# A change to a kernel

A Trainium2 kernel in raw Bass. Each change is traced through the code before it is run; then its result is given, and at the end why.

## The inputs

From the reference program:

~~~python
D_MODEL = 2048
BATCH = 1
SEQ = 256
DEPTH = 2
GRID_W = 64
CTX_LEN = 256
N_MIXERS = 2
MIXER_MLA = 0
MIXER_FOURIER = 1
N_MLA_LAYERS = (DEPTH + 1) // 2
N_FNO_LAYERS = DEPTH // 2
N_HEADS = 16
Q_LORA = 512
KV_LORA = 512
QK_NOPE = 128
QK_ROPE = 64
V_DIM = 128
ROPE_BASE = 10000.0
Q_BLOCK = 128
SM_SCALE = (QK_NOPE + QK_ROPE) ** -0.5
FNO_GROUPS = 8
FNO_GROUP_DIM = D_MODEL // FNO_GROUPS
D_FF = 5632
CONV_W = 3
NORM_EPS = 1e-6
N_MOD = 6
kernel_name = "hybrid_mla_fnet_convffn_dit"
_drawn_inputs = setup_inputs
def setup_inputs(seed: int = 0) -> dict:
    key = jax.random.key(seed)
    ks = jax.random.split(key, 20)
    nrm = jax.random.normal
    f32 = jnp.float32
    D = D_MODEL
    return {
        "x": nrm(ks[0], (BATCH, SEQ, D), f32),
        "c": nrm(ks[1], (BATCH, D), f32),
        "ctx": nrm(ks[2], (BATCH, CTX_LEN, D), f32),
        "c_ctx": nrm(ks[3], (D,), f32),
        "ada_w": nrm(ks[4], (DEPTH, D, N_MOD * D), f32) * D ** -0.5,
        "ada_b": nrm(ks[5], (DEPTH, N_MOD * D), f32) * 0.02,
        "norm1_g": 1.0 + 0.02 * nrm(ks[6], (DEPTH, D), f32),
        "norm2_g": 1.0 + 0.02 * nrm(ks[7], (DEPTH, D), f32),
        "mla_w_dqkv": nrm(ks[8], (N_MLA_LAYERS, D, Q_LORA + KV_LORA + QK_ROPE), f32) * D ** -0.5,
        "mla_q_norm_g": 1.0 + 0.02 * nrm(ks[9], (N_MLA_LAYERS, Q_LORA), f32),
        "mla_kv_norm_g": 1.0 + 0.02 * nrm(ks[10], (N_MLA_LAYERS, KV_LORA), f32),
        "mla_w_uq": nrm(ks[11], (N_MLA_LAYERS, Q_LORA, N_HEADS * (QK_NOPE + QK_ROPE)), f32) * Q_LORA ** -0.5,
        "mla_w_ukv": nrm(ks[12], (N_MLA_LAYERS, KV_LORA, N_HEADS * (QK_NOPE + V_DIM)), f32) * KV_LORA ** -0.5,
        "mla_w_o": nrm(ks[13], (N_MLA_LAYERS, N_HEADS * V_DIM, D), f32) * (N_HEADS * V_DIM) ** -0.5,
        "fno_w": nrm(ks[14], (N_FNO_LAYERS, D, D), f32) * D ** -0.5,
        "ffn_w_up": nrm(ks[15], (DEPTH, D, 2 * D_FF), f32) * D ** -0.5,
        "ffn_conv_w": nrm(ks[16], (DEPTH, CONV_W, 2 * D_FF), f32) * CONV_W ** -0.5,
        "ffn_conv_b": nrm(ks[17], (DEPTH, 2 * D_FF), f32) * 0.02,
        "ffn_w_down": nrm(ks[18], (DEPTH, D_FF, D), f32) * D_FF ** -0.5,
        "final_norm_g": 1.0 + 0.02 * nrm(ks[19], (D,), f32),
    }
def setup_inputs(seed=0):
    import zlib
    import numpy as np
    out = dict(_drawn_inputs(seed))
    spreads = {}
    factors = {'norm1_g': 6.941,
     'norm2_g': 2.841,
     'mla_q_norm_g': 8.0,
     'mla_kv_norm_g': 8.0,
     'ffn_conv_b': 3.589,
     'final_norm_g': 2.922}
    for name, (base, spread) in spreads.items():
        noise = np.random.default_rng([zlib.crc32(name.encode()), seed]).standard_normal(out[name].shape)
        drawn = base * np.exp(spread * noise) if base else spread * noise
        out[name] = __import__('jax').numpy.asarray(drawn.astype(out[name].dtype))
    for name, factor in factors.items():
        out[name] = (out[name] * factor).astype(out[name].dtype)
    return out
~~~

## The kernel

This version passes the check below. Parts that the changes do not touch are left out, as marked.

~~~python
from contextlib import ExitStack
import numpy as np
import concourse.bass as bass
from concourse import mybir
P = 128
D = 2048
KT = D // P
SEQ = 256
NTOK = 2 * SEQ
HEADS = 16
LORA = 512
LT = LORA // P
ROPE = 64
VD = 128
SM_SCALE = (128 + ROPE) ** -0.5
EPS = 1e-6
D_FF = 5632
FT = D_FF // P
PARTS = (32, 12)
UNIT = P
CH = 8 * UNIT
# ... lines 22 to 27 stand in the diff
TABLE_C = 2 * FREQS + 6
TABLE_S, TABLE_MS = TABLE_C + SEQ, TABLE_C + 2 * SEQ
DFT = TABLE_C + 3 * SEQ + 8
QUARTERS = 4
QK = KT // QUARTERS
MODS_EARLY = 2 * QUARTERS
N_EARLY = QUARTERS * KT
C_KR = 4 * QUARTERS
C_HEAD = C_KR + 2
N_HEAD = 2 * HEADS
C_WO = C_HEAD + N_HEAD
C_FFN0 = C_WO + 2 * KT
N_FFN = FT * 4 + FT * KT // 8
C_FNO = C_FFN0 + N_FFN
C_FFN1 = C_FNO + 2 * KT
N_CHUNKS = C_FFN1 + N_FFN
SH1, SC1, G1, SH2, SC2, G2 = range(6)
ADA_BLOCKS = [(G1, 1), (SC2, 1), (SH2, 1), (G2, 2), (6 + SC1, 2), (6 + SH2, 1), (6 + SC2, 1), (6 + G2, 1)]
B_DQKV, B_HEADS, B_WO, B_UP0, B_DOWN0, B_PART0, B_FNO, B_UP1 = range(8)
ADA_AT = [0]
for _first, _n in ADA_BLOCKS:
    ADA_AT.append(ADA_AT[-1] + KT * _n)
N_ADA = ADA_AT[-1]
def backbone(nc, xT, ctxT, cond, ada_late, ada_b, gains, lat_gains, early_w, weights, conv, consts, rope,
             dft, outT):
    f32, f32r = mybir.dt.float32, mybir.dt.float32r
    ALU, ACT, AX = mybir.AluOpType, mybir.ActivationFunctionType, mybir.AxisListType
    es = ExitStack()
    with es:
# ... lines 57 to 60 left out
        def at(name, shape, dtype, offset):
            return nc.alloc_sbuf_tensor_at(name, shape, dtype, offset=base + offset)
        def place(name, shape, dtype=f32):
            offset = cursor[0]
            cursor[0] += -(-4 * int(np.prod(shape[1:])) // 32) * 32
            assert cursor[0] <= room - 64, (name, cursor[0], room)
            return at(name, shape, dtype, offset)
# ... lines 68 to 71 left out
        h_pre = at("h_pre", [P, KT, SEQ], f32, h_at)
# ... lines 73 to 75 left out
        ada = place("ada", [P, ARING, D])
# ... lines 77 to 79 left out
        acc0 = place("acc0", [P, D])
# ... lines 81 to 85 left out
        cq_sq = at("cq_sq", [P, LT, SEQ], f32, rs_at + 4 * NTOK)
# ... lines 87 to 109 left out
        ckv = at("ckv", [P, LT, NTOK], f32, o)
        cq_hi = place("cq_hi", [P, LT, SEQ], f32r)
        o = cursor[0]
        cq_lo = place("cq_lo", [P, LT, SEQ], f32r)
        cq = at("cq", [P, LT, SEQ], f32, o)
        kr_hi = place("kr_hi", [P, 2, NTOK], f32r)
        kr_mix = place("kr_mix", [P, 2, NTOK], f32r)
        heads_at = cursor[0]
        qn_hi = place("qn_hi", [P, 2, SEQ], f32r)
        qn_lo = place("qn_lo", [P, 2, SEQ], f32r)
        kn_hi = place("kn_hi", [P, 2, NTOK], f32r)
        kn_lo = place("kn_lo", [P, 2, NTOK], f32r)
        v_hi = place("v_hi", [P, 2, 4, 2 * VD], f32r)
        v_lo = place("v_lo", [P, 2, 4, 2 * VD], f32r)
        qr_hi = place("qr_hi", [P, 2, SEQ], f32r)
        qr_mix = place("qr_mix", [P, 2, 2, SEQ], f32r)
        pt_at = cursor[0]
        pt_hi = place("pt_hi", [P, 4, SEQ], f32r)
        pt_lo = place("pt_lo", [P, 4, SEQ], f32r)
        rope_s = place("rope_s", [P, 2 * SEQ + P + 4])
        cos, sin, rot = rope_s[:, 0:SEQ], rope_s[:, SEQ:2 * SEQ], rope_s[:, 2 * SEQ:2 * SEQ + P]
        pairing = rope_s[:, 2 * SEQ + P:]
        early_rows = at("early_rows", [P, 2, 512], f32, phase_at)
        kv_sq = at("kv_sq", [P, LT, NTOK], f32, phase_at)
        early = [at("early0", [P, RING, CH], f32, ada_at), at("early1", [P, RING, CH], f32, phase_at + 4096)]
        silu_z = at("silu_z", [P, KT, 32], f32, sqt_at)
        hc_hi = at("hc_hi", [P, KT, SEQ], f32r, heads_at)
# ... lines 137 to 142 stand in the diff
        prob = at("prob", [P, 2, NTOK], f32, rs_at)
        qraw = at("qraw", [P, SEQ], f32, sqt_at)
        tq = at("tq", [P, SEQ], f32, sqt_at + 4 * SEQ)
        cursor[0] = phase_at
        a_hi = place("a_hi", [P, PARTS[0], SEQ], f32r)
        a_lo = place("a_lo", [P, PARTS[0], SEQ], f32r)
        cv = place("cv", [P, 2, 2, SEQ])
        ga = at("ga", [P, SEQ], f32, rs_at + 12 * SEQ)
        acc1 = place("acc1", [P, D])
        cursor[0] = phase_at
        cursor[0] += 64
        ab_hi = place("ab_hi", [P, 2, 2, AB], f32r)
        ab_lo = place("ab_lo", [P, 2, 2, AB], f32r)
        assert cursor[0] <= phase_at + 4 * PARTS[1] * SEQ
        cursor[0] = phase_at + 4 * PARTS[1] * SEQ
        dft_hi = place("dft_hi", [P, 2, DFT], f32r)
        o = cursor[0]
        dft_lo = place("dft_lo", [P, 2, DFT], f32r)
        dft_s = at("dft_s", [P, 2, DFT], f32, o)
        assert cursor[0] <= phase_at + 4 * PARTS[0] * SEQ
        cursor[0] = phase_at + 4 * PARTS[0] * SEQ
        f_hi = place("f_hi", [P, KT, SEQ], f32r)
        f_lo = place("f_lo", [P, KT, SEQ], f32r)
        bank = [es.enter_context(nc.psum_tensor(f"bank{i}", [P, 512], f32)) for i in range(8)]
        sem = lambda name: es.enter_context(nc.semaphore(name))
        raw_in = [sem(f"raw_in{s}") for s in range(RING)]
        ada_in = [sem(f"ada_in{s}") for s in range(ARING)]
        early_in = [sem(f"early_in{s}") for s in range(EARLY_RING)]
        x_in, ctx_in = [[sem(f"{n}_in{r}") for r in range(4)] for n in ("x", "ctx")]
        cond_in, const_in, small_in, conv_in, dft_in = (
            sem(n) for n in ("cond_in", "const_in", "small_in", "conv_in", "dft_in"))
        stored = sem("stored")
        hi_done, lo_done, chunk_used = sem("hi_done"), sem("lo_done"), sem("chunk_used")
        silu_c_done, silu_zero, silu_ready, ada_used, early_used = (
            sem("silu_c_done"), sem("silu_zero"), sem("silu_ready"), sem("ada_used"), sem("early_used"))
        rows_out, rows_turned = sem("rows_out"), sem("rows_turned")
        ada_rows, ada_turned = sem("ada_rows"), sem("ada_turned")
        acc_cleared, ada_summed, mod_done, scl_done = (
            sem("acc_cleared"), sem("ada_summed"), sem("mod_done"), sem("scl_done"))
        sq_done, sqt_done, norm_summed, var_done, std_done, rstd_done = (
            sem(n) for n in ("sq_done", "sqt_done", "norm_summed", "var_done", "std_done", "rstd_done"))
        sq0_done, lat_sq, lat_done, xr_done = sem("sq0_done"), sem("lat_sq"), sem("lat_done"), sem("xr_done")
        eps_set = sem("eps_set")
        pre_done, h_hi_done, h_ready = sem("pre_done"), sem("h_hi_done"), sem("h_ready")
        lat_pre, lat_hi, lat_ready = sem("lat_pre"), sem("lat_hi"), sem("lat_ready")
        kr_taken, kr_rot, kr_step, kr_hi_done, kr_ready, kr_zero = (
            sem("kr_taken"), sem("kr_rot"), sem("kr_step"), sem("kr_hi_done"), sem("kr_ready"), sem("kr_zero"))
        tile_done, tile_taken, y_done, y_free = sem("tile_done"), sem("tile_taken"), sem("y_done"), sem("y_free")
        v_done, v_hi_done, v_taken, kn_done, kn_hi_done, kn_taken, q0_done, qn_hi_done, qn_taken = (
            sem(n) for n in ("v_done", "v_hi_done", "v_taken", "kn_done", "kn_hi_done", "kn_taken", "q0_done", "qn_hi_done",
                             "qn_taken"))
        rq_taken, cos_done, rot_done, sin_done, rope_done, qr_hi_done, qr_moved, qr_ready = (
            sem(n) for n in ("rq_taken", "cos_done", "rot_done", "sin_done", "rope_done", "qr_hi_done",
                             "qr_moved", "qr_ready"))
        s_done, negmax_done, exp_done, rinv_done, prob_done = (
            sem(n) for n in ("s_done", "negmax_done", "exp_done", "rinv_done", "prob_done"))
        t_done, pt_hi_done, pt_ready, o_done, o_hi_done, o_taken = (
            sem(n) for n in ("t_done", "pt_hi_done", "pt_ready", "o_done", "o_hi_done", "o_taken"))
        wide_done, mid_done, left_done, silu_done, gated, a_hi_done, a_ready = (
            sem(n) for n in ("wide_done", "mid_done", "left_done", "silu_done", "gated", "a_hi_done", "a_ready"))
        dft_hi_done, dft_ready, ab_done, ab_hi_done, ab_ready, f_hi_done = (
            sem(n) for n in ("dft_hi_done", "dft_ready", "ab_done", "ab_hi_done", "ab_ready", "f_hi_done"))
        T_UP0, T_DFT = 4, 4 + 2 * FT
        T_UP1 = T_DFT + KT
        Y_WO, Y_FFN0 = 0, KT
        Y_FNO, Y_FFN1 = Y_FFN0 + 2 * KT, Y_FFN0 + 3 * KT
        NRM_KV, NRM_Q, NRM_L0F, NRM_L1, NRM_L1F, NRM_OUT = 2, 3, 4, 5, 6, 7
        H_L0F, H_L1, H_L1F, H_OUT = 32, 48, 64, 80
        SQ_ADDS = KT - 2
        FOURIER_AT = (5, 9, 13)
        WIDE_HI, WIDE_LO = (1, 3, 6, 9, 11, 13), (2, 5, 8, 11, 13, 16)
        PART_ADA = (0, 1, 4, 5)
        SPREAD = ((1, 5), (6, 10), (11, 16))
        MOD_G2 = (MODS_EARLY + 4, MODS_EARLY + 8)
        def one(ap):
            return ap.rearrange("p o n -> p (o n)")
        def row(t, i):
            return one(t[:, bass.ds(i, 1), :])
        def early_slot(a):
            return early[a // RING % 2][:, a % RING, :]
        def cq_bank(t):
# ... lines 224 to 229 stand in the diff
            return head_chunk(2 * j - 2) + 1 if j else C_HEAD
        def rope_chunk(j):
            return head_chunk(2 * j - 1) if j else C_HEAD + 1
        def kq_chunk(m):
            return head_chunk(m - 1) + (m - 1) % 2 if m else C_HEAD + 2
        B_K, B_Q, B_V, B_R = 0, 1, (2, 0), 2
        ROWS_BANK = [7] * len(ADA_BLOCKS)
        ROWS_BANK[B_HEADS] = 5
        block = es.enter_context(nc.Block())
        @block.sync
        def _(sp):
            def load_chunk(c, slot):
                sp.dma_start(raw[:, slot, :], one(weights[bass.ds(c, 1), :, :].rearrange("o p n -> p o n")))\
                    .then_inc(raw_in[slot], 16)
            def load_early(a):
                sp.dma_start(early_slot(a), early_w[a, :, :]).then_inc(early_in[a % EARLY_RING], 16)
            def follow_split(c, slot):
                if isinstance(c, int) and c + RING >= N_CHUNKS:
                    return
                sp.wait_ge(lo_done, c + 1)
                load_chunk(c + RING, slot)
            def follow_ada(a, slot):
                if isinstance(a, int) and a + ARING >= N_ADA:
                    return
                sp.wait_ge(ada_used, a + 1)
                sp.dma_start(ada[:, slot, :], one(ada_late[bass.ds(a + ARING, 1), :, :].rearrange("o p n -> p o n")))\
                    .then_inc(ada_in[slot], 16)
            sp.dma_start(cond_s[:, :, :], cond).then_inc(cond_in, 16)
            sp.dma_start(const_s[:, :, :], consts).then_inc(const_in, 16)
            for r in range(4):
                ks = slice(QK * r, QK * r + QK)
                sp.dma_start(ctx_s[:, ks, :], ctxT[:, ks, :]).then_inc(ctx_in[r], 16)
            for r in range(4):
                ks = slice(QK * r, QK * r + QK)
                sp.dma_start(x[:, ks, :], xT[:, ks, :]).then_inc(x_in[r], 16)
            for a in range(EARLY_RING):
                load_early(a)
            sp.dma_start(gain_s[:, :, :], gains).then_inc(small_in, 16)
            sp.dma_start(lgain_s[:, :, :], lat_gains).then_inc(small_in, 16)
            sp.dma_start(bias_s[:, :, :], ada_b).then_inc(small_in, 16)
            sp.dma_start(rope_s[:, :], rope).then_inc(small_in, 16)
            for a in range(EARLY_RING, N_EARLY):
                sp.wait_ge(early_used, a - EARLY_RING + 1)
                load_early(a)
                g, i = a // KT, a % KT - 12
                if g and i >= 0:
                    follow_split(4 * g + i - RING, i)
                elif i == 3:
                    for c in range(RING):
                        load_chunk(c, c)
            follow_split(C_KR - RING, 0)
            follow_split(C_KR - RING + 1, 1)
# ... lines 282 to 300 stand in the diff
            sp.dma_start(conv_s[:, :, :], conv[0]).then_inc(conv_in, 16)
            def square(c0, b, first=0):
                with sp.Fori(first, KT // 2 - 1) as i:
                    for t in range(2):
                        follow_ada(ADA_AT[b] + 2 * i + t, t)
                        for e in range(2):
                            follow_split(c0 + 4 * i + 2 * t + 4 + e, (c0 + 2 * t + e) % RING)
                for t in range(2):
                    follow_ada(ADA_AT[b] + KT - 2 + t, t)
                for c in range(c0 + 2 * KT, c0 + 2 * KT + 4):
                    follow_split(c, c % RING)
            def ffn(c0, layer):
                def up(c, a, turned=0, extra=False):
                    for s in range(2):
                        if a is not None:
                            follow_ada(a + s, (s + turned) % ARING)
                        for e in range(4):
                            if extra and s and e == 3:
                                follow_ada(a + 2, turned)
                            follow_split(c + 4 * s + 4 + e, (c0 + e) % RING)
                up(c0, None)
                b = B_UP1 if layer else B_UP0
                if layer == 0:
                    for late, (first, last) in enumerate(SPREAD):
                        with sp.Fori(first, last) as i:
                            up(c0 + 8 * i, ADA_AT[b] + 2 * (i - 1) + late, late % 2)
                        if late < 2:
                            up(c0 + 8 * last, ADA_AT[b] + 2 * (last - 1) + late, late, extra=True)
                else:
                    with sp.Fori(1, 8) as i:
                        up(c0 + 8 * i, ADA_AT[b] + 2 * (i - 1))
                    up(c0 + 64, ADA_AT[b] + 14)
                    with sp.Fori(9, 16) as i:
                        up(c0 + 8 * i, None)
                c1 = c0 + 4 * PARTS[0]
                with sp.Fori(0, 8) as i:
                    for t in range(2):
                        if layer == 0:
                            for e in range(2):
                                follow_ada(ADA_AT[B_DOWN0] + 4 * i + 2 * t + e, e)
                        for e in range(4):
                            follow_split(c1 + 8 * i + 4 * t + 4 + e, (c1 + e) % RING)
                c2 = c1 + 2 * PARTS[0]
                with sp.Fori(0, PARTS[1] // 2) as i:
                    up(c2 + 8 * i, ADA_AT[B_PART0] + 2 * i if layer == 0 else None)
                c3 = c2 + 4 * PARTS[1]
                if layer == 0:
                    sp.wait_ge(chunk_used, c2)
                    sp.dma_start(dft_s[:, :, :], dft).then_inc(dft_in, 16)
                for t in range(8):
                    if layer == 0 and t in PART_ADA:
                        a = PART_ADA.index(t)
                        follow_ada(ADA_AT[B_PART0] + 12 + a, a % ARING)
                    for c in range(c3 + 3 * t + 4, c3 + 3 * t + 7):
                        follow_split(c, c % RING)
            follow_ada(ADA_AT[B_WO], 0)
            for c in range(C_WO + 4, C_WO + 8):
                follow_split(c, c % RING)
            follow_ada(ADA_AT[B_WO] + 1, 1)
            square(C_WO, B_WO, first=1)
            ffn(C_FFN0, 0)
            sp.wait_ge(tile_taken, T_DFT)
            sp.dma_start(conv_s[:, :, :], conv[1]).then_inc(conv_in, 16)
            square(C_FNO, B_FNO)
            ffn(C_FFN1, 1)
            for q in range(4):
                sp.wait_ge(pre_done, H_OUT + 4 * (q + 1))
                sp.dma_start(outT[:, 4 * q:4 * q + 4, :], h_pre[:, 4 * q:4 * q + 4, :]).then_inc(stored, 16)
            sp.wait_ge(stored, 64)
        @block.gpsimd
        def _(pool):
            def residual_squares(round_, after):
# ... lines 373 to 376 left out
                for m in range(1, SQ_ADDS):
                    pool.wait_ge(sqt_done, t0 + m + 1)
                    pool.wait_ge(sq_done, a0 + m)
                    pool.tensor_tensor(sq[:, 0:SEQ], sq[:, 0:SEQ], sqt[:, m % 2, :], ALU.add).then_inc(sq_done, 1)
            def clear(b, accs):
                pool.wait_ge(ada_summed, b)
                for acc in accs:
                    pool.memset(acc[:, :], 0.0).then_inc(acc_cleared, 1)
            residual_squares(0, (o_taken, 1 + HEADS))
# ... lines 386 to 391 left out
        def _(act):
            def split(c, rounds):
                slot = rounds % RING
                act.wait_ge(raw_in[slot], 4 * (c - slot) + 16)
                if not (isinstance(c, int) and c < RING):
                    act.wait_ge(chunk_used, c - RING + 1)
                act.copy(w_hi[:, slot, :], raw[:, slot, :]).then_inc(hi_done, 1)
# ... lines 399 to 406 left out
            def row_std(n_sum):
                act.wait_ge(norm_summed, n_sum + 1)
                act.activation(rstd[:, 0:SEQ], bank[6][:, 0:SEQ], ACT.Sqrt, bias=eps[:, 0:1], scale=1.0 / D)\
# ... lines 410 to 448 left out
            def cq_square(t):
                act.wait_ge(chunk_used, C_KR - 2 + 2 * (t // 2))
# ... lines 451 to 454 left out
            split(C_KR, C_KR)
            split(C_KR + 1, C_KR + 1)
            for t in range(LT):
                cq_square(t)
            split(C_HEAD, C_HEAD)
            std(2, NTOK)
            split(C_HEAD + 1, C_HEAD + 1)
# ... lines 462 to 466 left out
            split(C_HEAD + 2, C_HEAD + 2)
            split(C_HEAD + 3, C_HEAD + 3)
# ... lines 469 to 525 left out
            split(C_HEAD + 4, C_HEAD + 4)
            keys_high(0)
            split(C_HEAD + 5, C_HEAD + 5)
            split(C_HEAD + 6, C_HEAD + 6)
            exps(0)
            for n in range(HEADS):
                c, more, j = head_chunk(n), n + 1 < HEADS, n // 2 + 1
                normalised_probs(n)
                if n % 2 and more:
# ... lines 535 to 537 left out
                if n == HEADS // 2:
# ... lines 539 to 541 left out
                if more:
                    keys_high(n + 1)
                if more:
                    queries_high(n + 1)
                if n % 2 and more:
# ... lines 547 to 550 left out
                if n % 2 == 0 and n + 2 < HEADS:
# ... lines 552 to 554 left out
                if more:
# ... lines 556 to 558 left out
            out_high(HEADS - 1)
# ... lines 560 to 652 left out
            square(C_WO, Y_WO, 0, (o_taken, 1 + HEADS))
# ... lines 654 to 673 left out
                if g:
                    back(g - 1)
            def start_fourier(m):
                if m in FOURIER_AT:
                    fourier(FOURIER_AT.index(m))
            normed(5, NRM_L1, H_L1, 6 + SH1, B_PART0, start_fourier)
            for g in range(len(FOURIER_AT), 9):
                fourier(g)
            square(C_FNO, Y_FNO, 2, (norm_summed, NRM_L1 + 1))
            normed(6, NRM_L1F, H_L1F, 6 + SH2, B_FNO, wide_splits(C_FFN1))
            ffn(C_FFN1, T_UP1, FT, Y_FFN1, 1, NRM_L1F + 1)
            row_std(NRM_OUT)
        @block.vector
        def _(dve):
            def split(c, slot):
                dve.wait_ge(hi_done, c + 1)
                dve.tensor_tensor(w_lo[:, slot, :], raw[:, slot, :], w_hi[:, slot, :].bitcast(f32), ALU.subtract)\
                    .then_inc(lo_done, 1)
            def lo_of(dst, src, hi_part, done):
                dve.tensor_tensor(dst, src, hi_part.bitcast(f32), ALU.subtract).then_inc(done, 1)
            def clear_accs(b):
                dve.wait_ge(ada_summed, b)
                n0 = (ADA_AT[b] - ADA_AT[B_UP0]) // KT
                for n, acc in enumerate((acc0, acc1)[:ADA_BLOCKS[b][1]]):
                    dve.memset(acc[:, :], 0.0).then_inc(acc_cleared, 1)
# ... lines 699 to 711 stand in the diff
                dve.wait_ge(ada_turned, b + 1)
                for i in range(n):
                    out, bias = [m[:, first + i, :].rearrange("p (q t) -> p t q", t=4) for m in (mod, bias_s)]
                    op = dve.tensor_tensor(out, bank[7][:, i * KT:(i + 1) * KT].rearrange("p (t q) -> p t q", t=4), bias,
                                           ALU.add)
                op.then_inc(mod_done, 1)
            def scales(i, scale, gain, need):
                dve.wait_ge(mod_done, need)
                dve.scalar_tensor_tensor(scl[:, i, :], scale, 1.0, gain_s[:, gain, :], ALU.add, ALU.mult)\
                    .then_inc(scl_done, 1)
            def invert(k, cols):
                dve.wait_ge(std_done, k)
                dve.reciprocal(rstd[:, 0:cols], rstd[:, 0:cols]).then_inc(rstd_done, 1)
                dve.wait_ge(rstd_done, k)
            dve.memset(eps[:, :], EPS).then_inc(eps_set, 1)
            dve.memset(psum_row[:, :], 0.0).then_inc(y_free, 2)
            dve.memset(negmax[:, :], 0.0).then_inc(o_taken, 1)
            dve.memset(rinv[:, :], 0.0).then_inc(tile_taken, 4)
            dve.memset(silu_z[:, :, :], 0.0).then_inc(silu_zero, 1)
            dve.memset(kr_hi[ROPE:P, 0, :].bitcast(f32), 0.0).then_inc(kr_zero, 1)
            dve.memset(kr_hi[0:ROPE, 1, :].bitcast(f32), 0.0).then_inc(kr_zero, 1)
            def variance(cols, n):
                dve.tensor_scalar(rstd[:, 0:cols], bank[6][:, 0:cols], 1.0 / n, EPS, ALU.mult, ALU.add)\
                    .then_inc(var_done, 1)
            def first_mods(g):
                ks = slice(QK * g, QK * g + QK)
                dve.wait_ge(rows_turned, g + 1)
                first = bank[6][:, 0:2 * 2 * KT].rearrange("p (k m s) -> p m k s", m=2, s=2)
                dve.tensor_tensor(mod_c[:, :, ks], first[:, :, ks, 1], bias_s[:, 0:2, ks], ALU.add).then_inc(mod_done, 1)
                dve.tensor_tensor(mod[:, 0:2, ks], first[:, :, ks, 0], bias_s[:, 0:2, ks], ALU.add).then_inc(mod_done, 1)
                for i, md in ((1, mod_c), (0, mod)):
                    dve.wait_ge(mod_done, 2 * g + 2 - i)
                    dve.scalar_tensor_tensor(scl[:, i, ks], md[:, SC1, ks], 1.0, gain_s[:, 0, ks], ALU.add, ALU.mult)\
                        .then_inc(scl_done, 1)
                dve.wait_ge(scl_done, 2 * g + 2)
            def normalised(g, j):
                k, context = tile_of(g, j)
                dst, src, cols = (ctx_s, ctx_s, slice(0, SEQ)) if context else (h_pre, x, slice(SEQ, NTOK))
                dve.tensor_tensor(dst[:, k, :], src[:, k, :], rstd[:, cols], ALU.mult).then_inc(xr_done, 1)
# ... lines 751 to 755 left out
            def kr_take():
                dve.wait_ge(chunk_used, C_HEAD)
                dve.tensor_copy(kro[:, :], bank[7][:, :]).then_inc(kr_taken, 1)
            def kr_turn():
                dve.wait_ge(kr_rot, 1)
                dve.tensor_tensor(krt[:, :], bank[7][:, 0:SEQ], sin, ALU.mult).then_inc(kr_step, 1)
                dve.tensor_tensor(kro[:, SEQ:NTOK], kro[:, SEQ:NTOK], cos, ALU.mult).then_inc(kr_step, 1)
                dve.wait_ge(kr_step, 2)
                dve.tensor_tensor(kro[:, SEQ:NTOK], kro[:, SEQ:NTOK], krt[:, :], ALU.add).then_inc(kr_step, 1)
# ... lines 765 to 768 left out
                lo_of(kr_mix[ROPE:P, 0, :], kro[ROPE:P, :], kr_hi[ROPE:P, 1, :], kr_ready)
            def kv_normalise():
                invert(2, NTOK)
                dve.wait_ge(norm_summed, NRM_Q + 1)
                dve.tensor_scalar(sq[:, 0:SEQ], bank[6][:, 0:SEQ], 1.0 / LORA, EPS, ALU.mult, ALU.add)\
                    .then_inc(var_done, 1)
                for m in range(LT):
                    dve.scalar_tensor_tensor(ckv[:, m, :], bank[m][:, :], lgain_s[:, 1, m:m + 1], rstd[:, :],
                                             ALU.mult, ALU.mult).then_inc(lat_pre, 1)
            dve.wait_ge(norm_summed, 2)
            variance(NTOK, D)
            invert(1, NTOK)
            for g in range(QUARTERS):
                for j in range(2 * QK):
                    normalised(g, j)
            dve.wait_ge(small_in, 16 * 4)
            split(0, 0)
            for g in range(QUARTERS):
                first_mods(g)
                for j in range(2 * QK):
                    first_lo(g, j)
                    if g == 0 and j == 1:
                        split(1, 1)
                split(4 * g + 2, 2)
                split(4 * g + 3, 3)
# ... lines 794 to 799 stand in the diff
            variance(NTOK, LORA)
            split(C_HEAD, C_HEAD % RING)
            kv_normalise()
            split(C_HEAD + 1, (C_HEAD + 1) % RING)
            for m in range(LT):
                dve.wait_ge(lat_hi, m + 1)
                lo_of(ckv_lo[:, m, :], ckv[:, m, :], ckv_hi[:, m, :], lat_ready)
            dve.wait_ge(std_done, 3)
            dve.reciprocal(sq[:, 0:SEQ], sq[:, 0:SEQ]).then_inc(rstd_done, 1)
            dve.wait_ge(rstd_done, 3)
            for m in range(LT):
                dve.scalar_tensor_tensor(cq[:, m, :], cq_bank(m), lgain_s[:, 0, m:m + 1], sq[:, 0:SEQ],
                                         ALU.mult, ALU.mult).then_inc(lat_pre, 1)
            kr_take()
            for m in range(LT):
                dve.wait_ge(lat_hi, LT + m + 1)
                lo_of(cq_lo[:, m, :], cq[:, m, :], cq_hi[:, m, :], lat_ready)
            def v_low(j, e):
                dve.wait_ge(v_hi_done, 2 * j + e + 1)
                lo_of(v_lo[:, j % 2, 2 * e:2 * e + 2, :], bank[B_V[e]][:, :].rearrange("p (t n) -> p t n", t=2),
                      v_hi[:, j % 2, 2 * e:2 * e + 2, :], v_taken)
            def keys_low(m):
                dve.wait_ge(kn_hi_done, m + 1)
                lo_of(kn_lo[:, m % 2, :], bank[B_K][:, :], kn_hi[:, m % 2, :], kn_taken)
            def queries_low(m):
                dve.wait_ge(qn_hi_done, m + 1)
                dve.scalar_tensor_tensor(qn_lo[:, m % 2, :], bank[B_Q][:, 0:SEQ], SM_SCALE,
                                         qn_hi[:, m % 2, :].bitcast(f32), ALU.mult, ALU.subtract).then_inc(qn_taken, 1)
            def rope_cos(j):
                dve.wait_ge(rq_taken, j + 1)
                dve.scalar_tensor_tensor(tq[:, :], qraw[:, :], SM_SCALE, cos, ALU.mult, ALU.mult).then_inc(cos_done, 1)
            def rope_sin(j):
                dve.wait_ge(rot_done, j + 1)
                dve.wait_ge(cos_done, j + 1)
                dve.scalar_tensor_tensor(qraw[:, :], bank[B_R][:, 0:SEQ], SM_SCALE, sin, ALU.mult, ALU.mult)\
                    .then_inc(sin_done, 1)
                dve.wait_ge(sin_done, j + 1)
                dve.tensor_tensor(tq[:, :], tq[:, :], qraw[:, :], ALU.add).then_inc(rope_done, 1)
# ... lines 838 to 847 left out
            def probs_low(n, qt):
                dve.wait_ge(pt_hi_done, 2 * n + qt + 1)
                lo_of(pt_lo[:, :, qt * P:(qt + 1) * P], bank[6 + qt][:, :].rearrange("p (t n) -> p t n", t=4),
                      pt_hi[:, :, qt * P:(qt + 1) * P], pt_ready)
            def out_low(n):
                dve.wait_ge(o_hi_done, n + 1)
                lo_of(row(h_lo, n), bank[3][:, 0:SEQ], row(h_hi, n), o_taken)
            def head_split(c):
                if c <= C_WO + 3:
                    split(c, c % RING)
            def head_ada(a):
                ada_step(a // KT, a % KT, a % ARING, a)
            v_low(0, 0)
            split(C_HEAD + 2, (C_HEAD + 2) % RING)
            kr_turn()
            v_low(0, 1)
            rope_cos(0)
            kr_low()
            queries_low(0)
            rope_sin(0)
            rope_low(0)
            split(C_HEAD + 3, (C_HEAD + 3) % RING)
            keys_low(0)
            split(C_HEAD + 4, (C_HEAD + 4) % RING)
            split(C_HEAD + 5, (C_HEAD + 5) % RING)
            split(C_HEAD + 6, (C_HEAD + 6) % RING)
# ... lines 874 to 885 stand in the diff
                        keys_low(n + 1)
                    if n == HEADS // 2:
# ... lines 888 to 900 stand in the diff
                        maximum(n + 1, 0)
                    head_split(c + 5)
# ... lines 903 to 909 stand in the diff
                    head_split(c + 4)
                    if more:
                        keys_low(n + 1)
                        rope_sin(j)
                        queries_low(n + 1)
                        rope_low(j)
                    probs_low(n, 0)
                    probs_low(n, 1)
                    if more:
                        maximum(n + 1, 0)
                    head_split(c + 5)
                    if more:
                        maximum(n + 1, 1)
            def residual(m, e, gate, *after):
                dve.wait_ge(*after)
                xm = row(x, m)
                g = one(mod[:, gate:gate + 1, bass.ds(m, 1)])
                dve.scalar_tensor_tensor(xm, bank[e][:, 0:SEQ], g, xm, ALU.mult, ALU.add).then_inc(y_free, 1)
            def square(c0, b, gate, first=0):
                with dve.Fori(first, KT // 2 - 1) as i:
                    for t in range(2):
                        m, c = 2 * i + t, c0 + 4 * i + 2 * t
                        ada_step(b, m, t, ADA_AT[b] + 2 * i + t)
                        split(c + 4, (c0 + 2 * t) % RING)
                        residual(m, 4 + t, gate, chunk_used, c + 2)
                        split(c + 5, (c0 + 2 * t + 1) % RING)
                c = c0 + 2 * KT
                ada_step(b, KT - 2, 0, ADA_AT[b] + KT - 2)
                residual(KT - 2, 4, gate, chunk_used, c - 2)
                ada_step(b, KT - 1, 1, ADA_AT[b] + KT - 1)
# ... lines 940 to 942 left out
            def normed(k, h0, i, shift, results=None, between=None):
# ... lines 944 to 946 left out
                for m in range(KT + 2):
                    if m < KT:
                        dve.scalar_tensor_tensor(h_pre[:, m, :], x[:, m, :], scl[:, i, m:m + 1], rstd[:, 0:SEQ],
                                                 ALU.mult, ALU.mult).then_inc(pre_done, 1)
                    if m >= 2:
                        j = m - 2
                        dve.wait_ge(h_hi_done, h0 + j + 1)
                        dve.scalar_tensor_tensor(h_lo[:, j, :], h_pre[:, j, :], mod[:, shift, j:j + 1],
                                                 h_hi[:, j, :].bitcast(f32), ALU.add, ALU.subtract).then_inc(h_ready, 1)
                    if between:
                        between(m)
            def ffn(c0, T0, P0, layer):
                dve.wait_ge(conv_in, 16 * (layer + 1))
                def pair(c, Pn, f, j, s, middle=None):
                    split(c + 4, c0 % RING)
                    split(c + 5, (c0 + 1) % RING)
                    for g in range(2):
# ... lines 964 to 968 left out
                        dve.scalar_tensor_tensor(v[:, 1:SEQ], b[:, 0:SEQ - 1], t[:, :, 0], v[:, 1:SEQ],
                                                 ALU.mult, ALU.add).then_inc(left_done, 1)
                        dve.wait_ge(left_done, 2 * Pn + g + 1)
                        dve.scalar_tensor_tensor(v[:, 0:SEQ - 1], b[:, 1:SEQ], t[:, :, 2], v[:, 0:SEQ - 1],
                                                 ALU.mult, ALU.add).then_inc(tile_taken, 1)
                        split(c + 6 + g, (c0 + 2 + g) % RING)
                    dve.wait_ge(silu_done, Pn + 1)
                    dve.tensor_tensor(ga[:, :], cv[:, s, 0, :], cv[:, s, 1, :], ALU.mult).then_inc(gated, 1)
# ... lines 977 to 982 left out
                def both(late):
                    def ops(i, s):
                        n = s + late
                        ada_step(B_UP0, i - 1 + n // 2, n % 2, ADA_AT[B_UP0] + 2 * (i - 1) + n)
                    return ops
                def single(b, late=0):
                    def ops(i, s):
                        ada_step(b, 2 * (i - late) + s, s, ADA_AT[b] + 2 * (i - late) + s)
# ... lines 991 to 993 left out
                def wide_pairs():
                    split(c0 + 8, (c0 + 8) % RING)
                    split(c0 + 9, (c0 + 9) % RING)
                    for f in range(2):
                        for g in range(2):
# ... lines 999 to 1001 left out
                            dve.scalar_tensor_tensor(v[:, 1:SEQ], b[:, 0:SEQ - 1], taps[:, :, 0], v[:, 1:SEQ],
                                                     ALU.mult, ALU.add).then_inc(left_done, 1)
                            dve.wait_ge(left_done, 2 * P0 + t + 1)
                            dve.scalar_tensor_tensor(v[:, 0:SEQ - 1], b[:, 1:SEQ], taps[:, :, 2], v[:, 0:SEQ - 1],
                                                     ALU.mult, ALU.add).then_inc(tile_taken, 1)
                        split(c0 + 10 + f, (c0 + 10 + f) % RING)
                    for f in range(2):
# ... lines 1009 to 1011 left out
                        dve.tensor_tensor(ga[:, :], cv[:, f, 0, :], cv[:, f, 1, :], ALU.mult).then_inc(gated, 1)
# ... lines 1013 to 1017 left out
                if layer == 0:
                    for late, (first, last) in enumerate(SPREAD):
                        with dve.Fori(first, last) as i:
# ... lines 1021 to 1031 left out
                def down(i, t, results=None):
                    m = 2 * i + t
                    if layer == 0:
                        for e in range(2):
                            ada_step(B_DOWN0, m, e, ADA_AT[B_DOWN0] + 2 * m + e)
# ... lines 1037 to 1057 left out
                for t in range(8):
                    if layer == 0:
                        if t in PART_ADA:
                            a = PART_ADA.index(t)
                            ada_step(B_PART0, 12 + a, a % ARING, ADA_AT[B_PART0] + 12 + a)
# ... lines 1063 to 1075 left out
            def wo_start():
                dve.wait_ge(ada_summed, B_HEADS + 1)
                ada_step(B_WO, 0, 0, ADA_AT[B_WO])
                out_low(HEADS - 1)
# ... lines 1080 to 1088 left out
                ada_step(B_WO, 1, 1, ADA_AT[B_WO] + 1)
            wo_start()
            square(C_WO, B_WO, G1, first=1)
# ... lines 1092 to 1132 left out
            for m in range(KT):
                dve.scalar_tensor_tensor(h_pre[:, m, :], x[:, m, :], gain_s[:, 4, m:m + 1], rstd[:, 0:SEQ],
                                         ALU.mult, ALU.mult).then_inc(pre_done, 1)
        @block.tensor
        def _(pe):
            def product(out, slot, u, hi_part, lo_part, first, last):
                wh = w_hi[:, slot, u * UNIT:(u + 1) * UNIT]
                wl = w_lo[:, slot, u * UNIT:(u + 1) * UNIT]
                pe.matmul(out, wh, hi_part, start=first, stop=False)
                pe.matmul(out, wh, lo_part, start=False, stop=False)
                return pe.matmul(out, wl, hi_part, start=False, stop=last)
            def moving(out, a_h, a_l, b_h, b_l, first, last):
                pe.matmul(out, a_h, b_h, start=first, stop=False)
# ... lines 1146 to 1167 left out
            def acc_rows(b):
                pe.wait_ge(ada_used, ADA_AT[b + 1])
# ... lines 1170 to 1214 left out
            def both_streams(out, slot, u, k):
                product(out[:, 0:SEQ], slot, u, hc_hi[:, k, :], hc_lo[:, k, :], k == 0, False)
                return product(out[:, SEQ:NTOK], slot, u, h_hi[:, k, :], h_lo[:, k, :], False, k == KT - 1)
            def latent_kv(g, t, kk):
                k, slot, u = QK * g + kk, t // 2 * 2, (t % 2) * QK + kk
                product(bank[t][:, 0:SEQ], slot, u, hc_hi[:, k, :], hc_lo[:, k, :], k == 0, False)
                return product(bank[t][:, SEQ:NTOK], slot, u, h_hi[:, k, :], h_lo[:, k, :], False, k == KT - 1)
            def latent_cq(g, t, kk):
                k, slot, u = QK * g + kk, t // 2 * 2 + 1, (t % 2) * QK + kk
                return product(cq_bank(t), slot, u, h_hi[:, k, :], h_lo[:, k, :], k == 0 and t % 2 == 0,
# ... lines 1225 to 1300 left out
            rope_keys(C_KR, 0, 0, 2)
            pe.wait_ge(var_done, 2)
            lat_sum(cq_sq, SEQ, 2 * LT)
            rope_keys(C_KR, 0, 2, 8)
            rope_keys(C_KR + 1, 1)
# ... lines 1306 to 1399 left out
            for n in range(HEADS):
                j, more = n // 2 + 1, n + 1 < HEADS
                if n == HEADS // 2:
                    acc_rows(0)
                if n % 2 and more:
                    rope_queries(j)
                if more:
                    keys(n + 1)
                if n == HEADS // 2:
                    acc_turn(0)
                if n % 2 and more:
                    rotate(j)
                if more:
                    queries(n + 1)
                if n == HEADS // 2:
                    pe.wait_ge(mod_done, MODS_EARLY + 1)
                if not more:
                    wo_part(0, 0, HEADS - 2)
                transposes(n)
                if n % 2 == 0 and n + 2 < HEADS:
                    values(j, 0)
                    values(j, 1)
                if more:
                    scores(n + 1)
                else:
                    acc_rows(B_HEADS)
                    wo_part(1, 0, HEADS // 2)
                outputs(n)
            wo_part(1, HEADS // 2, HEADS - 2)
            wo_part(0, HEADS - 2, HEADS)
            wo_part(1, HEADS - 2, HEADS)
            acc_turn(B_HEADS)
            def square(c0, Y0, hh, hl, first=0):
                with pe.Fori(first, KT // 2) as i:
# ... lines 1434 to 1523 left out
            square(C_WO, Y_WO, h_hi, h_lo, first=1)
# ... lines 1525 to 1572 left out
def weight_stream(w_dqkv, w_uq, w_ukv, w_o, fno_w, w_up, w_down):
    out = np.empty((N_CHUNKS, P, CH), np.float32)
    at = [0]
    def put(chunks):
        out[at[0]:at[0] + len(chunks)] = chunks
        at[0] += len(chunks)
# ... lines 1579 to 1586 left out
    q = w_uq.reshape(LORA, HEADS, P + ROPE)
    kv = w_ukv.reshape(LORA, HEADS, P + VD)
# ... lines 1589 to 1600 left out
    for n in range(HEADS - 1):
# ... lines 1602 to 1604 left out
        if n % 2 == 0 and n < HEADS - 2:
            put(values(n // 2 + 1))
    put(as_chunks(tile_blocks(w_o)))
    for layer in range(2):
        if layer:
            mirrored = fno_w.reshape(KT // 2, 2, P, D).copy()
            mirrored[:, 1] = mirrored[:, 1, ::-1]
            put(as_chunks(tile_blocks(mirrored.reshape(D, D))))
# ... lines 1613 to 1624 left out
    assert at[0] == N_CHUNKS
# ... lines 1626 to 1651 left out
def kernel(**inputs):
# ... lines 1653 to 1660 left out
    aw = g["ada_w"].reshape(2, D, 6, D)
    rows = aw.reshape(2, KT, P, 6, 2, CH).transpose(0, 3, 1, 4, 2, 5).reshape(12, KT, 2, P, CH)
    early = aw[0, :, 0:2].reshape(KT, P, 2, QUARTERS, QK * P).transpose(3, 0, 1, 2, 4).reshape(N_EARLY, P, CH)
    late = _np.empty((N_ADA, P, D), _np.float32)
    for b, (first, n) in enumerate(ADA_BLOCKS):
        late[ADA_AT[b]:ADA_AT[b + 1]] = rows[first:first + n].transpose(1, 0, 3, 2, 4).reshape(-1, P, D)
    conv = _np.concatenate([g["ffn_conv_w"], g["ffn_conv_b"][:, None]], 1)
    conv = conv.reshape(2, 4, 2, FT, P).transpose(0, 4, 3, 2, 1).reshape(2, P, 2 * FT, 4)
    arrays = {
# ... lines 1670 to 1672 left out
        "ada_late": late,
        "ada_b": columns(g["ada_b"].reshape(12, D)),
# ... lines 1675 to 1693 left out
    return _np.ascontiguousarray(got.transpose(2, 1, 0)).reshape(1, SEQ, D)
~~~

## The check

Each version is built for the chip and then run in the instruction-level simulator with its race detector on. The run must end, and the outputs must be finite and agree with the reference within bounds. A version can fail by a data race, a semaphore race, a deadlock, NaN or inf, wrong values, a read of memory that it has not written, or a refusal by the build. The simulator fills memory that was never written with NaN and refuses most reads of bytes that still belong to an earlier tile. The race detector takes semaphore waits and drains, with what follows from them, as order. Queue order serves between TensorE's matmuls and transposes, except in the row-tile case below; on another engine it does not order a compute instruction's write after an earlier compute instruction's read, whatever the distance. It also counts as data races, when nothing orders them, two engines on one PSUM bank and 32-partition quadrant, reads included; two matmuls from different row tiles of one tiling mode into one bank and quadrant; and two Pool instructions in which different Q7 cores both read or both write the same 16 partitions, the cores being counted from each operand's start partition. A wait on an engine's compute instruction covers its earlier compute instructions. Most reads of SBUF or PSUM bytes last written under another tensor's name are refused, padding included.

## Change 1, to the kernel above

~~~diff
--- before.py
+++ after.py
@@ -22,6 +22,7 @@
 RING = 4
 EARLY_RING = 2 * RING
 ARING = 2
+BEFORE = 3
 GRID_W = 64
 FREQS = SEQ // 2 + 1
 AB = 2 * FREQS + 6
@@ -137,6 +138,8 @@
         ctx_sq = at("ctx_sq", [P, KT, SEQ], f32, heads_at)
         hc_lo = at("hc_lo", [P, KT, SEQ], f32r, heads_at + 4 * KT * SEQ)
         ctx_s = at("ctx_s", [P, KT, SEQ], f32, heads_at + 4 * KT * SEQ)
+        ada_first = at("ada_first", [P, D], f32, heads_at + 8 * KT * SEQ)
+        assert heads_at + 8 * KT * SEQ + 4 * D <= pt_at + 8 * 4 * SEQ
         kro = at("kro", [P, NTOK], f32, pt_at + 2048)
         krt = at("krt", [P, SEQ], f32, pt_at + 4096)
         assert heads_at + 8 * KT * SEQ <= pt_at + 2048
@@ -224,6 +227,9 @@
             return bank[4 + t // 2][:, t % 2 * SEQ:(t % 2 + 1) * SEQ]
         def tile_of(g, j):
             return QK * g + j // 2, j % 2 == 0
+        def pair_ada(p):
+            first = BEFORE + 3 * p if p < BEFORE else 4 * p
+            return range(first, first + (3 if p < BEFORE else 4))
         def head_chunk(n):
             return C_HEAD + 3 + 2 * n
         def value_chunk(j):
@@ -282,19 +288,25 @@
             sp.wait_ge(early_used, N_EARLY)
             for s in range(ARING):
                 sp.dma_start(ada[:, s, :], ada_late[s, :, :]).then_inc(ada_in[s], 16)
-            for c in range(C_KR - RING + 2, C_HEAD + 7):
+            sp.dma_start(ada_first[:, :], ada_late[ARING, :, :]).then_inc(ada_in[0], 16)
+            for c in range(C_KR - RING + 2, C_KR):
                 follow_split(c, c % RING)
+            follow_ada(1, 1)
+            for c in range(C_KR, C_HEAD + 7):
+                follow_split(c, c % RING)
+                if c == C_KR + 1:
+                    follow_ada(2, 0)
             for n in range(HEADS):
-                a, c = 4 * (n // 2), head_chunk(n)
+                a, c = pair_ada(n // 2), head_chunk(n)
                 if n % 2:
-                    follow_ada(a + 3, 1)
+                    follow_ada(a[-1], a[-1] % ARING)
                 else:
-                    follow_ada(a, 0)
-                    follow_ada(a + 1, 1)
+                    follow_ada(a[0], a[0] % ARING)
+                    follow_ada(a[1], a[1] % ARING)
                 if c + 4 <= C_WO + 3:
                     follow_split(c + 4, (c + 4) % RING)
-                if n % 2 == 0:
-                    follow_ada(a + 2, 0)
+                if n % 2 == 0 and len(a) > 3:
+                    follow_ada(a[2], a[2] % ARING)
                 if c + 5 <= C_WO + 3:
                     follow_split(c + 5, (c + 5) % RING)
             sp.wait_ge(t_done, 2 * HEADS)
@@ -699,13 +711,14 @@
                 dve.wait_ge(acc_cleared, n0 + n + 1)
             def ada_step(b, k, e, a):
                 width, slot = ADA_BLOCKS[b][1], e % ARING
+                chunk = ada_first[:, :] if isinstance(a, int) and a == ARING else ada[:, slot, :]
                 dve.wait_ge(ada_in[slot], 8 * (a - slot) + 16)
                 acc, col = (acc0, acc1)[e % width], one(silu_c[:, bass.ds(k, 1), 0:1])
                 if isinstance(a, int) and a in (ADA_AT[B_DQKV], ADA_AT[B_HEADS], ADA_AT[B_WO]):
-                    dve.tensor_scalar(acc[:, :], ada[:, slot, :], col, None, ALU.mult).then_inc(ada_used, 1)
+                    dve.tensor_scalar(acc[:, :], chunk, col, None, ALU.mult).then_inc(ada_used, 1)
                     return
                 dve.wait_ge(ada_used, a - width + 1)
-                dve.scalar_tensor_tensor(acc[:, :], ada[:, slot, :], col, acc[:, :], ALU.mult, ALU.add)\
+                dve.scalar_tensor_tensor(acc[:, :], chunk, col, acc[:, :], ALU.mult, ALU.add)\
                     .then_inc(ada_used, 1)
             def mods(b):
                 first, n = ADA_BLOCKS[b]
@@ -794,6 +807,8 @@
                 if g < QUARTERS - 1:
                     split(4 * g + 4, 0)
                     split(4 * g + 5, 1)
+            for a in range(BEFORE):
+                ada_step(B_DQKV, a, a, a)
             split(C_KR, C_KR % RING)
             split(C_KR + 1, (C_KR + 1) % RING)
             dve.wait_ge(norm_summed, NRM_KV + 1)
@@ -874,12 +889,12 @@
             maximum(0, 0)
             maximum(0, 1)
             for n in range(HEADS):
-                c, more, j, a = head_chunk(n), n + 1 < HEADS, n // 2 + 1, 4 * (n // 2)
+                c, more, j, a = head_chunk(n), n + 1 < HEADS, n // 2 + 1, pair_ada(n // 2)
                 inverse(n)
                 if n % 2 == 0:
                     if n == HEADS // 2:
                         dve.wait_ge(ada_summed, 1)
-                    head_ada(a)
+                    head_ada(a[0])
                     if n:
                         out_low(n - 1)
                     if more:
@@ -888,13 +903,14 @@
                         mods(0)
                     if more:
                         queries_low(n + 1)
-                    head_ada(a + 1)
+                    head_ada(a[1])
                     probs_low(n, 0)
                     probs_low(n, 1)
                     head_split(c + 4)
                     if n + 2 < HEADS:
                         v_low(j, 0)
-                    head_ada(a + 2)
+                    if len(a) > 3:
+                        head_ada(a[2])
                     if n + 2 < HEADS:
                         v_low(j, 1)
                     if more:
@@ -903,7 +919,7 @@
                     if more:
                         maximum(n + 1, 1)
                 else:
-                    head_ada(a + 3)
+                    head_ada(a[-1])
                     out_low(n - 1)
                     if more:
                         rope_cos(j)
~~~

### Trace

1. The diff in order.
   - Constants: `BEFORE = 3`.
   - SBUF: new `ada_first` [P, 2048] f32 at `heads_at + 8 * KT * SEQ`, with an assert.
   - Index helper `pair_ada(p)`.
   - sync: a third late-modulation DMA into `ada_first` on `ada_in[0]`; the chunk loop is cut at `C_KR`, with `follow_ada(1, 1)` and `follow_ada(2, 0)` put in; the head loop uses `pair_ada`.
   - vector `ada_step`: the source is `ada_first` when `a == ARING`.
   - vector: three `ada_step(B_DQKV, a, a, a)` before `split(C_KR, ...)`.
   - vector head loop: indices from `pair_ada`, and the middle step is conditional.

2. Index check. `pair_ada(0)` is 3..5, `pair_ada(1)` is 6..8, `pair_ada(2)` is 9..11, `pair_ada(3)` is 12..15, `pair_ada(4)` is 16..19 and `pair_ada(7)` is 28..31. With 0..2 done beforehand, all 32 rows are covered once and in order. At n = 8 the first is 16 = `ADA_AT[B_HEADS]`, so the block change stays behind `dve.wait_ge(ada_summed, 1)`. For three-element pairs, even n does a[0] and a[1], and odd n does a[-1]; `len(a) > 3` drops only the duplicate. This closes on the numbers.

3. Space. From `heads_at`: qn_hi 2048, qn_lo 2048, kn_hi 4096, kn_lo 4096, v_hi 8192, v_lo 8192, qr_hi 2048, qr_mix 4096, so `pt_at = heads_at + 34816`. `ada_first` spans 32768..40960. The assert asks 40960 <= 34816 + 8192 = 43008, which holds. The region shares bytes with the second half of qr_mix, with pt_hi, with the start of pt_lo, and with `kro` (36864..38912) and `krt` (38912..39936). `hc_lo` and `ctx_s` end at 32768, so they are clear of it.

4. Can `kro` overwrite `ada_first` while step a = 2 still reads it? Both are Vector instructions, and queue order does not order a write after a read. `kr_take` has `dve.wait_ge(chunk_used, C_HEAD)`, which needs PE to finish chunks C_KR and C_KR + 1. Their low parts come from `split(C_KR, ...)` and `split(C_KR + 1, ...)`, placed after the three steps, with `lo_done` incremented there. A wait on an engine's compute instruction covers its earlier compute instructions, so `chunk_used` >= C_HEAD covers the read, given that PE waits for `lo_done` (that wait is in left-out lines). `krt` and pt_hi come later in the same chain.

5. Deadlock in the new order? The three steps need only the DMAs issued right after `sp.wait_ge(early_used, N_EARLY)`. sync then does `follow_split` for C_KR - 2 and C_KR - 1, which wait for `lo_done` C_KR - 1 and C_KR, all from splits before the steps. `follow_ada(1, 1)` waits `ada_used` >= 2, reached by the second step. `follow_ada(2, 0)` after c = C_KR + 1 waits `ada_used` >= 3, reached by the third. Nothing circular appears.

6. Refill counts. `follow_ada(1, 1)` loads row 3 into slot 1, taking `ada_in[1]` to 32; step 3 waits 8 * 2 + 16 = 32. `follow_ada(2, 0)` loads row 4 into slot 0, taking `ada_in[0]` to 48; step 4 waits 48. `follow_ada(3, 1)` loads row 5, taking `ada_in[1]` to 48, and step 5 waits 48. The totals agree. Slot 0's refill after `ada_used` >= 3 comes after row 0 was read. The last one, 31, loads row 33 as before.

7. Totals are not the whole question: which increments can meet each wait? On sync, the lines are
   `sp.dma_start(ada[:, s, :], ada_late[s, :, :]).then_inc(ada_in[s], 16)` for s = 0, 1, and then at once
   `sp.dma_start(ada_first[:, :], ada_late[ARING, :, :]).then_inc(ada_in[0], 16)`.
   No wait stands between the s = 0 DMA and the `ada_first` DMA, so both can be in flight on `ada_in[0]`. The consumer, step a = 0, has `dve.wait_ge(ada_in[slot], 8 * (a - slot) + 16)`, that is `ada_in[0]` >= 16, while the semaphore can climb to 32 from two sources.

8. Does issue order on one queue make the first 16 belong to row 0? The Trainium skill on DMA says a DMA's increment is made up of separate completions from up to 16 engines, that completion is not FIFO per issuing engine, and that when two DMAs in flight share one semaphore the first threshold can be passed by the second's early completions while the first has not fully landed. Here eight engines of each could give 16. Row 0 in `ada[:, 0, :]` would then be read while part of it is still arriving.

9. Is there some other order that closes it? Before step 0 the Vector engine's printed waits are on `rows_turned`, `hi_done` and the like, which concern early rows and weight chunks, not the late DMA. Step 0 has no other wait on the row-0 transfer. Step 1 waits `ada_in[1]` >= 16, with one DMA in flight there. Step 2 waits 32, which needs both DMAs whole and is sound; only the 16 is ambiguous.

10. Does the existing code share a semaphore like this elsewhere? `small_in` takes four DMAs but is waited at 64, and `stored` takes four and is waited at 64: full totals. `follow_split` and `follow_ada` issue the next DMA on a slot's semaphore only after `lo_done` or `ada_used` shows the previous one consumed, and the early ring has eight semaphores for eight slots. The new DMA is therefore the one place where an intermediate threshold meets two outstanding transfers.

11. Remaining places, briefly. `ada_first` is written under its own name before step 2, and `chunk` chooses it only for integer a = 2. The operands are SBUF f32 of the same shape, legal for Vector. `silu_c` is now read earlier; its producer is ScalarE, and `rows_turned` follows products that use it, though the PE wait on it is in left-out lines. `acc0` is first written by the multiply-only form at a = 0, and each later step of that block waits `ada_used` for the one before.

12. Weighing. Allocation, counts, deadlock and the reuse by `kro` all hold on the printed lines. The one fault is `ada_in[0]` >= 16 with two unordered increments of 16 outstanding. It is structural, visible on every schedule to a detector that asks which increments can meet a wait. The same fault leaves the row-0 read unordered with its DMA, but its root is the wait, so a semaphore race is the expected first report.

Verdict before the run: it fails with a semaphore race (chance of passing: 6 in 100).

### Result

The version failed with a semaphore race.

~~~text
SemaphoreRace: DVE (I-4259) waits for semaphore $104 ada_in0 >= 16, which can be met by SP (I-294) (incremented it to 16) and also by SP (I-296) (incremented it to 32): on hardware the wait may pass after either.
~~~

## Trying a fix

Steps 7 and 8 found this fault. The DVE wait for `ada_in0` >= 16 is step a = 0; SP I-296, taking it to 32, is the `ada_first` DMA, while I-294, taking it to 16, loads row 0. Row 2 needs its own semaphore.

~~~diff
--- before.py
+++ after.py
@@ -171,4 +171,5 @@
         raw_in = [sem(f"raw_in{s}") for s in range(RING)]
         ada_in = [sem(f"ada_in{s}") for s in range(ARING)]
+        ada_first_in = sem("ada_first_in")
         early_in = [sem(f"early_in{s}") for s in range(EARLY_RING)]
         x_in, ctx_in = [[sem(f"{n}_in{r}") for r in range(4)] for n in ("x", "ctx")]
@@ -289,5 +290,5 @@
             for s in range(ARING):
                 sp.dma_start(ada[:, s, :], ada_late[s, :, :]).then_inc(ada_in[s], 16)
-            sp.dma_start(ada_first[:, :], ada_late[ARING, :, :]).then_inc(ada_in[0], 16)
+            sp.dma_start(ada_first[:, :], ada_late[ARING, :, :]).then_inc(ada_first_in, 16)
             for c in range(C_KR - RING + 2, C_KR):
                 follow_split(c, c % RING)
@@ -712,6 +713,12 @@
             def ada_step(b, k, e, a):
                 width, slot = ADA_BLOCKS[b][1], e % ARING
-                chunk = ada_first[:, :] if isinstance(a, int) and a == ARING else ada[:, slot, :]
-                dve.wait_ge(ada_in[slot], 8 * (a - slot) + 16)
+                chunk = ada[:, slot, :]
+                if isinstance(a, int) and a == ARING:
+                    chunk = ada_first[:, :]
+                    dve.wait_ge(ada_first_in, 16)
+                elif isinstance(a, int) and a < ARING:
+                    dve.wait_ge(ada_in[slot], 16)
+                else:
+                    dve.wait_ge(ada_in[slot], 8 * (a - slot) + 16 * slot)
                 acc, col = (acc0, acc1)[e % width], one(silu_c[:, bass.ds(k, 1), 0:1])
                 if isinstance(a, int) and a in (ADA_AT[B_DQKV], ADA_AT[B_HEADS], ADA_AT[B_WO]):
~~~

Row 0 alone can now bring `ada_in[0]` to 16, and row 4 follows only after `ada_used` >= 3. Slot 0 then counts 16, 32, 48 for rows 0, 4, 6, matching 8 * a; slot 1 keeps its counts. One semaphore is added, and about 113 are printed. The main risk is a left-out use of `ada_in`, or a second fault around the bytes of `ada_first` that the first report hid. Chance of passing: 84 in 100.

The patched version passed the check.

The run confirms the separate count and the waits together; the patched version was not run on a chip. The patch cures the fault, keeps the third early row and gives up no overlap, at the price of one semaphore. The forecast's "matching 8 * a" holds for rows 4 and 6 but not for row 0, where 8 * a is 0 and the new branch waits for 16. The printed code shows no other place to mend.

## Why change 1 failed

The rule that decides the case comes from the message and from the Trainium skill on DMA: two DMAs in flight must not share a semaphore when an intermediate value is waited for. Before the change, each refill on a slot's semaphore followed a wait on `ada_used` for the row that it replaced, so it was ordered after the wait for that row.

On a chip. A run could go wrong: the skill reports stale data measured on trn2 in this pattern, so row 0 could be read before it has all landed. This kernel was not run on a chip.

The trace in hindsight. Step 7 found the two outstanding DMAs, and step 8 applied the rule that decides the case. The recount of steps 2, 3 and 6 agrees.

Step 4 (PE waiting for `lo_done` before it counts `chunk_used`) and step 11 (the producer of `silu_c`) rested on left-out lines. The patched version keeps the placement of `ada_first`, the early steps and the sync order, so its pass settles those doubts and step 5 for the simulator. Step 12's unordered row-0 read is the same fault, which the patched version does not have.

To carry over. When a change adds a prefetch DMA on a ring slot's existing semaphore, check whether the slot's earlier DMA can still be in flight; if so, a wait for the first 16 names neither transfer, even though the totals agree.
